# A change to a kernel

A Trainium2 kernel in raw Bass. Each change is traced through the code before it is run; then its result is given, and at the end why.

## The inputs

From the reference program:

~~~python
D_MODEL = 1024
BATCH = 1
SEQ = 256
DEPTH = 2
HEAD_DIM = 64
QBLOCK = 128
ROPE_THETA = 10000.0
PLE_DIM = 256
LN_EPS = 1e-5
RMS_EPS = 1e-6
NEG = -1e30
BIG = 1e30
A_HEADS = 8
IDX_HEADS = 8
IDX_DIM = 64
DSA_TOPK_MAX = 256
B_HEADS = 8
CMP_LEN = 32
CMP_STRIDE = 16
SEL_LEN = 32
SEL_BLOCKS_MAX = 8
WINDOW = 512
C_HEADS = 16
FORGET_BIAS_INIT = 3.0
N_EXPERTS = 64
TOP_K = 8
N_GROUPS = 8
TOPK_GROUPS = 4
D_EXPERT = 256
ROUTED_SCALE = 2.5
EXPERT_BLOCK = 256
N_EVEN = (DEPTH + 1) // 2
N_ODD = DEPTH // 2
ALPHA = (2.0 * DEPTH) ** 0.25
BETA = (8.0 * DEPTH) ** -0.25
MIX_A = A_HEADS * HEAD_DIM
MIX_B = B_HEADS * HEAD_DIM
MIX_EVEN = MIX_A + MIX_B
MIX_ODD = C_HEADS * HEAD_DIM
EVEN_SPLITS = (MIX_A, HEAD_DIM, HEAD_DIM, IDX_HEADS * IDX_DIM, IDX_DIM, IDX_HEADS, MIX_B, 6 * HEAD_DIM, 3 * B_HEADS)
EVEN_COLS = sum(EVEN_SPLITS)
ODD_SPLITS = (MIX_ODD, MIX_ODD, MIX_ODD, C_HEADS)
ODD_COLS = sum(ODD_SPLITS)
kernel_name = 'hybrid_dsa_nsa_fox_moe_trunk'
~~~

The reference program's inputs, by name, type and shape:

~~~text
x: float32 [1, 256, 1024]
p: float32 [2, 1, 256, 256]
ev_w_in: float32 [1, 1024, 2144]
ev_b_gate: float32 [1, 24]
ev_cmp_pos_k: float32 [1, 32, 64]
ev_cmp_w1_k: float32 [1, 2048, 64]
ev_cmp_w2_k: float32 [1, 64, 64]
ev_cmp_pos_v: float32 [1, 32, 64]
ev_cmp_w1_v: float32 [1, 2048, 64]
ev_cmp_w2_v: float32 [1, 64, 64]
ev_w_o: float32 [1, 1024, 1024]
od_w_in: float32 [1, 1024, 3088]
od_b_f: float32 [1, 16]
od_w_o: float32 [1, 1024, 1024]
ln1_g: float32 [2, 1024]
ln1_b: float32 [2, 1024]
ln2_g: float32 [2, 1024]
ln2_b: float32 [2, 1024]
router_w: float32 [2, 1024, 64]
router_bias: float32 [2, 64]
exp_w1: float32 [2, 64, 1024, 256]
exp_w3: float32 [2, 64, 1024, 256]
exp_w2: float32 [2, 64, 256, 1024]
sh_w1: float32 [2, 1024, 256]
sh_w3: float32 [2, 1024, 256]
sh_w2: float32 [2, 256, 1024]
ple_w_gate: float32 [2, 1024, 1024]
ple_w_proj: float32 [2, 256, 1024]
ple_norm_g: float32 [2, 1024]
~~~

## The kernel

This version passes the check below. Parts that the changes do not touch are left out, as marked.

~~~python
from contextlib import ExitStack
import numpy as np
import concourse.bass as bass
from concourse import mybir
ALU = mybir.AluOpType
ACT = mybir.ActivationFunctionType
F32 = mybir.dt.float32
F32R = mybir.dt.float32r
BF16 = mybir.dt.bfloat16
AX_X = mybir.AxisListType.X
P = 128
D = 1024
DC = D // P
SEQ = 256
NT = SEQ // P
DEPTH = 2
# ... lines 17 to 22 left out
ALPHA = (2.0 * DEPTH) ** 0.25
# ... lines 24 to 41 left out
ODD_COLS = 3 * D + FOX_HEADS
# ... lines 43 to 48 left out
PIECE = 512
# ... lines 50 to 94 left out
def build_trunk(nc, a, out):
    with ExitStack() as ctx:
# ... lines 97 to 99 left out
        def sem(name):
            if name not in sems:
                sems[name] = ctx.enter_context(nc.semaphore(name))
            return sems[name]
        ps = ctx.enter_context(nc.psum_tensor("ps", [P, 8, 512], F32))
        ring = sb("ring", RING, SLOT)
        const = sb("const", C_END)
        x_tok = sb("x_tok", NT, D)
        xT = sb("xT", DC, SEQ)
# ... lines 109 to 113 left out
        y_hi = nc.alloc_sbuf_tensor_at("y_hi", [P, D], F32R, offset=qkT_at)
        y_lo = nc.alloc_sbuf_tensor_at("y_lo", [P, D], F32R, offset=qkT_at + 4 * D)
        x_lo = nc.alloc_sbuf_tensor_at("x_lo", [P, NT, D], F32R, offset=qkT_at + 8 * D)
        hT = qkT[:, 16, :].rearrange("p (f n) -> p f n", f=2)
        roped = sb("roped", NT, 2048)
# ... lines 119 to 123 left out
        x_hi = nc.alloc_sbuf_tensor_at("x_hi", [P, NT, D], F32R, offset=xT_at)
# ... lines 125 to 127 left out
        o_tok = sb("o_tok", NT, D)
        gb_row = sb("gb_row", 2, D)
# ... lines 130 to 140 left out
        scores = roped[:, :, :].rearrange("p t n -> p (t n)").rearrange("p (u n) -> p u n", u=4)
        cmp_w1 = o_tok[:, :, :].rearrange("p t n -> p (t n)").rearrange("p (l f) -> p l f", l=CMP_LEN)
        h_silu_all = roped[:, 0, 0:512]
        h_all = roped[:, 0, 512:1024]
# ... lines 145 to 153 left out
        v_fox = proj[:, :, :].rearrange("p t n -> p (t n)")[:, 0:NT * D].rearrange("p (t n) -> p t n", t=NT)
# ... lines 155 to 157 left out
        aug_q = proj_flat[:, NT * D:NT * D + 8 * SEQ].rearrange("p (h n) -> p h n", h=8)
# ... lines 159 to 166 left out
        h_silu = roped[:, 0, 1536:1792]
        h_exp = roped[:, 0, 1792:2048]
# ... lines 169 to 171 left out
        chosen = roped[:, 1, 0:128].rearrange("p (t n) -> p t n", t=NT)
        place = roped[:, 1, 128:256].rearrange("p (t n) -> p t n", t=NT)
        gates_over = roped[:, 1, 256:384].rearrange("p (t n) -> p t n", t=NT)
# ... lines 175 to 209 left out
        proj_pieces = {
            0: [(512, 1024), (1024, 1536), (1536, 2048), (2048, EVEN_COLS), (0, 512)],
            1: [(3 * D, ODD_COLS)] + [(c, c + PIECE) for c in range(0, 3 * D, PIECE)],
# ... lines 213 to 215 left out
        for L in range(DEPTH):
# ... lines 217 to 219 left out
            for n, (c0, c1) in enumerate(proj_pieces[L % 2]):
                static_item([piece(w_in, c0, c1)], ("proj_mm", L, n))
            for n in range(2):
                static_item([piece_by_head(w_o, n * PIECE, (n + 1) * PIECE)], ("wo_mm", L, n))
# ... lines 224 to 227 left out
            static_item([((0, 2 * D), (2, D), a["ple_w_proj"][L].rearrange("(p c) n -> p c n", c=2))], ("ple_mm", L, 0))
            for n in range(2):
                static_item([piece(a["ple_w_gate"][L], n * PIECE, (n + 1) * PIECE)], ("ple_mm", L, 1 + n))
        def release_value(rel):
# ... lines 232 to 240 left out
            return sem(f"ple_mm{L}"), NT * 2 + n if n else NT
        loaded, down_loaded_at = [], []
        total, down_total = [0] * RING, [0] * RING
        for k, (parts, (_, _, e)) in enumerate(items):
# ... lines 245 to 262 left out
        def ffn_views(slot):
            w1 = ring[:, slot, 0:UP_N].rearrange("p (c f) -> p c f", c=DC)
            w3 = ring[:, slot, UP_N:2 * UP_N].rearrange("p (c f) -> p c f", c=DC)
            w2 = ring[:, slot, DOWN0:DOWN0 + 2 * D].rearrange("p (c n) -> p c n", c=2)
            return w1, w3, w2
        def by_f(h, t):
            return h.rearrange("p (f n) -> p f n", f=2)[:, :, t * P:(t + 1) * P]
        QKT_BATCHES = [((5, 6, 7, 8), 0), ((9,), 2), ((10, 11, 12, 13), 0), ((4,), 2), ((14, 15), 3), ((0, 1, 2, 3), 5)]
        def proj_bank(j, t):
            return 6 + t if j == 4 else 4 + (2 * j + t) % 4
        def rope_views(t, src, n, dst):
            to = o_tok if src == QA else roped
            if src == KS:
                return (proj[:, t, KS:KS + 4 * HD].rearrange("p (n q h k) -> p n q h k", n=2, q=2, h=2)[:, :, 0],
                        roped[:, t, dst * HD:(dst + 4) * HD].rearrange("p (n q h k) -> p n q h k", n=2, q=2, h=2)[:, :, 0],
                        const[:, C_COS + 32 * t:C_COS + 32 * t + 32], const[:, C_SIN + 32 * t:C_SIN + 32 * t + 32])
            return (proj[:, t, src:src + n * HD].rearrange("p (n h k) -> p n h k", n=n, h=2),
                    to[:, t, dst * HD:(dst + n) * HD].rearrange("p (n h k) -> p n h k", n=n, h=2),
                    const[:, C_COS + 32 * t:C_COS + 32 * t + 32], const[:, C_SIN + 32 * t:C_SIN + 32 * t + 32])
        def rope(eng, step, src, dst, cs, sn, tmp, rows_=P):
            n = src.shape[1]
            c = cs.unsqueeze(1).unsqueeze(1)
            s = sn.unsqueeze(1).to_broadcast([rows_, n, 32])
            tmp = tmp[0:rows_, 0:n * 32].rearrange("p (n k) -> p n k", n=n)
            step(eng.tensor_tensor(tmp, src[:, :, 1, :], s, ALU.mult))
            step(eng.tensor_tensor(dst, src, c.to_broadcast([rows_, n, 2, 32]), ALU.mult))
            step(eng.tensor_tensor(dst[:, :, 0, :], dst[:, :, 0, :], tmp, ALU.subtract))
            step(eng.tensor_tensor(tmp, src[:, :, 0, :], s, ALU.mult))
            return eng.tensor_tensor(dst[:, :, 1, :], dst[:, :, 1, :], tmp, ALU.add)
        UNITS = {0: [(what, t, g) for what, t in (("sel", 0), ("win", 0), ("sel", 1), ("dsa", 0), ("win", 1), ("dsa", 1))
                     for g in range(2)],
                 1: [("fox", t, g) for t in range(NT) for g in range(4)]}
        FIRST_UNIT = (0, len(UNITS[0]))
        OUTS = {0: [(7, 0, 3, 4), (6, 0, 7, 0), (7, 1, 9, 4), (6, 1, 11, 0)],
                1: [(6, 0, 1, 0), (7, 0, 3, 4), (6, 1, 5, 0), (7, 1, 7, 4)]}
        CMP_STEP = (6, 12)
        FIRST_SCORES = (1, 2)
# ... lines 300 to 305 stand in the diff
            return [4 * g + 2 * j + parity for parity in range(2) for j in range(2)]
        @block.sync
        def _(sp):
            rows_of = "(p c) f -> p (c f)"
            def up_load(slot, w1, w3):
                gate_load(slot, w1)
                lin_load(slot, w3)
            def gate_load(slot, w1):
                sp.dma_start(ring[:, slot, 0:UP_N], w1.rearrange(rows_of, c=DC)).then_inc(w1_loaded[slot], 16)
            def lin_load(slot, w3):
                sp.dma_start(ring[:, slot, UP_N:2 * UP_N], w3.rearrange(rows_of, c=DC)).then_inc(w_loaded[slot], 16)
            def down_load(slot, w2):
                sp.dma_start(ring[:, slot, DOWN0:DOWN0 + 2 * D], w2.rearrange(rows_of, c=2)).then_inc(down_loaded[slot], 16)
            def ffn_load(slot, w1, w3, w2):
                up_load(slot, w1, w3)
                down_load(slot, w2)
            def over_load(L, e):
                up = rows_of
                done = sem(f"over_loaded{L}")
                sp.dma_start(ring[:, 0, 0:UP_N], a["exp_w1"][L, e].rearrange(up, c=DC)).then_inc(done, 16)
                sp.dma_start(ring[:, 0, UP_N:2 * UP_N], a["exp_w3"][L, e].rearrange(up, c=DC)).then_inc(done, 16)
                sp.dma_start(ring[:, 0, DOWN0:DOWN0 + 2 * D], a["exp_w2"][L, e].rearrange(up, c=2)).then_inc(done, 16)
            sp.dma_start(x_tok[:, 0, :], a["x"][0, 0:P, :]).then_inc(sem("x_loaded0"), 16)
            sp.dma_start(ident, a["const"][:, C_ID:C_ID + P]).then_inc(sem("ident_loaded"), 16)
            for L in range(DEPTH):
                k = first_item[L]
                e0 = shared_item[L] + 1
                end = e0 + NE + 3
                while k < end:
                    if k == e0 + UNROLL:
                        def two_slots(s, c0, c1):
                            return ring[:, s:s + 2, c0:c1] if s + 1 < RING else ring[:, s::1 - RING, c0:c1]
                        with sp.Fori(1, NE // UNROLL) as i:
                            for u in range(0, UNROLL, 2):
                                s = (e0 + u) % RING
                                two = bass.ds(i * UNROLL + u, 2)
                                sp.wait_ge(sem("exp_gate"), i * 2 + (L * PAIRS + u // 2 - 1))
                                sp.dma_start(two_slots(s, 0, UP_N), a["exp_w1"][L, two].rearrange("e (p c) f -> p e (c f)", c=DC))\
                                  .then_inc(w1_loaded[s], 16)
                                sp.wait_ge(sem("exp_up"), i * 2 + (L * PAIRS + u // 2 - 1))
                                sp.dma_start(two_slots(s, UP_N, 2 * UP_N), a["exp_w3"][L, two].rearrange("e (p c) f -> p e (c f)", c=DC))\
                                  .then_inc(w_loaded[s], 16)
                                sp.wait_ge(sem("exp_down"), i * 2 + (L * PAIRS + u // 2 - 1))
                                sp.dma_start(two_slots(s, DOWN0, DOWN0 + 2 * D), a["exp_w2"][L, two].rearrange("e (p c) f -> p e (c f)", c=2))\
                                  .then_inc(down_loaded[s], 16)
                        k = e0 + NE
                        sp.wait_ge(sem("over_flag"), L + 1)
                        flag = sp.value_load(over_int[0:1, 0:1], min_val=0, max_val=1)
                        with sp.If(flag > 0):
                            sp.wait_ge(sem("exp_down"), (L + 1) * PAIRS)
                            over_load(L, 0)
                            with sp.Fori(1, NE) as e:
                                sp.wait_ge(sem(f"over_added{L}"), e)
                                over_load(L, e)
                            sp.wait_ge(sem(f"over_added{L}"), NE)
                        continue
                    if k >= RING:
                        sp.wait_ge(*release_value(items[k - RING][1]))
                    parts = items[k][0]
                    if parts == "shared":
                        ffn_load(k % RING, a["sh_w1"][L], a["sh_w3"][L], a["sh_w2"][L])
                    elif parts == "expert":
                        e = k - e0
                        ffn_load(k % RING, a["exp_w1"][L, e], a["exp_w3"][L, e], a["exp_w2"][L, e])
                    elif k == 0:
                        (_, (c, n), src), = parts
                        for c0 in (0, 2):
                            sp.dma_start(slot_view(k, n, c)[:, c0:c0 + 2, :], src[:, c0:c0 + 2, :]).then_inc(sem(f"first_rows{c0}"), 16)
                        sp.dma_start(x_tok[:, 1, :], a["x"][0, P:SEQ, :]).then_inc(sem("x_loaded1"), 16)
                        sp.dma_start(slot_view(k, n, c)[:, DC // 2:DC, :], src[:, DC // 2:DC, :]).then_inc(w_loaded[0], 16)
                    else:
                        for (lo, hi), (c, n), src in parts:
                            sp.dma_start(slot_view(k, n, c), src).then_inc(w_loaded[k % RING], 16)
                    if k == 0:
# ... lines 380 to 390 stand in the diff
            pool.wait_ge(w_loaded[1], loaded[1])
            pool.dma_start(bgate[:, :], a["ev_b_gate"][0].partition_broadcast(P)).then_inc(sem("bias_loaded"), 16)
            pool.dma_start(fox_b[:, :], a["od_b_f"][0].partition_broadcast(P)).then_inc(sem("bias_loaded"), 16)
            pe_t = qkT[:, 16, 0:2 * HD]
            pool.dma_start(pe_t[0:CMP_LEN, 0:HD], a["ev_cmp_pos_k"][0]).then_inc(sem("cmp_loaded"), 16)
            pool.dma_start(pe_t[0:CMP_LEN, HD:2 * HD], a["ev_cmp_pos_v"][0]).then_inc(sem("cmp_loaded"), 16)
            pool.dma_start(cmp_w1[0:HD], a["ev_cmp_w1_k"][0].rearrange("(l d) f -> d l f", d=HD)).then_inc(sem("cmp_loaded"), 16)
            pool.dma_start(cmp_w1[HD:P], a["ev_cmp_w1_v"][0].rearrange("(l d) f -> d l f", d=HD)).then_inc(sem("cmp_loaded"), 16)
            pool.wait_ge(sem("small_zero"), 1)
            pool.dma_start(small[0:HD, 0:HD], a["ev_cmp_w2_k"][0]).then_inc(sem("cmp_loaded"), 16)
            pool.dma_start(small[0:HD, HD:2 * HD], a["ev_cmp_w2_v"][0]).then_inc(sem("cmp_loaded"), 16)
            def load_layer(L):
                if L == 0:
                    pool.wait_ge(sem("proj_mm0"), NT)
                else:
                    pool.wait_ge(sem("router_mm"), NT * L)
                    pool.wait_ge(sem("router_dve"), NT * L)
                    pool.wait_ge(sem(f"pT_tp{L - 1}"), NT)
                pool.dma_start(router_w[:, :, :], a["router_w"][L].rearrange("(p c) n -> p c n", c=DC)).then_inc(sem("layer_loaded"), 16)
                pool.dma_start(router_b[:, :], a["router_bias"][L].partition_broadcast(P)).then_inc(sem("layer_loaded"), 16)
                pool.dma_start(p_tok[:, :, :], a["p"][L, 0].rearrange("(t p) n -> p t n", p=P)).then_inc(sem("layer_loaded"), 16)
                load_rows(L, 0)
            def load_rows(L, n):
                g, b = (("ln1_g", "ln1_b"), ("ln2_g", "ln2_b"), ("ple_norm_g", "ple_norm_g"))[n]
                if 3 * L + n:
                    pool.wait_ge(sem("gb_used"), NT * (3 * L + n))
                pool.dma_start(gb_row[:, 0, :], a[g][L].partition_broadcast(P)).then_inc(sem("gb_loaded"), 16)
                pool.dma_start(gb_row[:, 1, :], a[b][L].partition_broadcast(P)).then_inc(sem("gb_loaded"), 16)
            load_layer(0)
            steps = [0]
            def step(ins):
# ... lines 422 to 425 left out
            for n, (src, heads, dst) in enumerate(((KA, 1, 8), (QB, 8, 20), (KS, 2, 28), (QA, 8, 0))):
# ... lines 427 to 433 left out
                ins.then_inc(sem("roped"), 1)
                pool.wait_ge(sem("roped"), n + 1)
            for L in range(DEPTH):
                if L:
                    load_layer(L)
                for v, (what, t, g) in enumerate(UNITS[L % 2]):
# ... lines 440 to 461 left out
        def _(pe):
# ... lines 463 to 469 left out
            def wait_chunk(j, t, c):
                if c == 0 and t == 0:
                    pe.wait_ge(sem("xT_half"), j + 1)
                elif c == (DC // 2 if t == 0 else 0):
                    wait_tile("xT", j, t)
# ... lines 475 to 478 left out
            def unit_scores(L, u):
# ... lines 480 to 483 left out
                for j in range(2):
                    heads = [(unit_slots(g)[2 * half + j], slice(HD * half, HD * half + HD),
# ... lines 486 to 507 left out
            def attention(L):
# ... lines 509 to 511 left out
                for u in range(U + 4):
                    if L == 0 and u == 5:
                        pe.wait_ge(sem("roped"), 4)
# ... lines 515 to 545 left out
                    if u >= 4:
                        v = u - 4
                        what, t, g = units[v]
                        bank = out_bank(what, g)
                        pe.wait_ge(sem("pT_copied"), B + v + 1)
                        if t and (bank, t) not in opened:
                            n = [e[0:2] for e in OUTS[L]].index((bank, 0))
                            pe.wait_ge(sem("oT_act" if n % 2 == 0 else "oT_dve"), 2 * L + n // 2 + 1)
                        probs = pT[:, v % 2, 0:4 * (t + 1) * P].rearrange("p (s c k) -> p s c k", s=4, c=t + 1)
                        first = (bank, t) not in opened
                        opened.add((bank, t))
                        c0 = (2 * g % 4) * P
                        for c in range(t + 1):
                            if what == "fox":
                                for j in range(2):
                                    for half in range(2):
                                        h = unit_slots(g)[2 * half + j]
                                        ins = pe.matmul(ps[half * HD:(half + 1) * HD, bank, c0 + j * P:c0 + (j + 1) * P],
                                                        v_fox[:, c, h * HD:(h + 1) * HD], probs[:, 2 * half + j, c, :],
                                                        start=first and c == 0 and j == 0, stop=c == t, skip_group_check=True)
                            else:
                                for half in range(2):
                                    ins = pe.matmul(ps[half * HD:(half + 1) * HD, bank, c0:c0 + 2 * P],
# ... lines 569 to 585 left out
            def transpose_pairs(m):
                blocks, bank = QKT_BATCHES[m]
                for n, b in enumerate(blocks):
                    for t in range(NT):
                        ins = pe.transpose(ps[:, bank + n // 2, (n % 2) * SEQ + t * P:(n % 2) * SEQ + (t + 1) * P],
                                           (o_tok if b < 4 else roped)[:, t, b * P:(b + 1) * P], ident)
                ins.then_inc(sem("qkT_tp"), 1)
            def wo(L, t, n, chunks):
# ... lines 594 to 596 left out
                w = slot_view(k, PIECE, DC)
                for c in chunks:
                    ins = pe.matmul(ps[:, 2 * t + n, :], xT[:, c, t * P:(t + 1) * P], w[:, c, :],
# ... lines 600 to 602 left out
            for L in range(DEPTH):
                if L % 2 == 0:
# ... lines 605 to 607 left out
                    def project_first():
                        c0, c1 = proj_pieces[0][0]
                        w = slot_view(0, c1 - c0, DC)
                        def chunks(t, first, last):
                            for c in range(first, last):
                                ins = pe.matmul(ps[:, 4 + t, 0:c1 - c0], xT[:, c, t * P:(t + 1) * P],
# ... lines 614 to 621 left out
                        wait_tile("xT", 3 * L, 0)
# ... lines 623 to 628 left out
                        wait_tile("xT", 3 * L, 1)
# ... lines 630 to 633 left out
                    def index_scores(batch):
                        if batch == 0:
                            pe.wait_ge(sem("qkT_copied"), 2)
                        for n in range(4 * batch, 4 * batch + 4):
                            t, h = n // HEADS, n % HEADS
                            r = slice(HD * (h % 2), HD * (h % 2) + HD)
# ... lines 640 to 651 left out
                    def compressed_hidden(part):
                        if part == 0:
                            pe.wait_ge(sem("cmp_blk"), 1)
                        for l in range(8 * part, 8 * part + 8):
                            for half in range(2):
                                r = slice(HD * half, HD * half + HD)
# ... lines 658 to 673 left out
                    def project_tile(j, t, between=()):
# ... lines 675 to 681 left out
                        for c in range(DC):
                            ins = pe.matmul(ps[:, proj_bank(j, t), 0:c1 - c0], xT[:, c, t * P:(t + 1) * P],
# ... lines 684 to 717 left out
                    pe.wait_ge(sem("roped"), 3)
# ... lines 719 to 723 left out
                else:
                    kf, kq = first_item[L], first_item[L] + 1
                    pe.wait_ge(sem(f"ple_out{L - 1}"), 2)
                    transpose_tile(x_tok, 0)
                    for t in range(NT):
# ... lines 729 to 732 left out
                        for c in range(DC):
                            wait_chunk(3 * L, t, c)
                            ins = pe.matmul(ps[:, 6, t * FOX_HEADS:(t + 1) * FOX_HEADS], xT[:, c, t * P:(t + 1) * P],
                                            w[:, c, :], start=(c == 0), stop=(c == DC - 1))
                        ins.then_inc(sem(f"proj_mm{L}"), 1)
                        w = slot_view(kq, PIECE, DC)
                        for b in range(4):
                            if b == 2 and t == 0:
                                pe.wait_ge(sem(f"ple_out{L - 1}"), 4)
                                transpose_tile(x_tok, 1)
                            for c in range(DC):
                                ins = pe.matmul(ps[:, b // 2, (b % 2) * SEQ + t * P:(b % 2) * SEQ + (t + 1) * P],
                                                w[:, c, b * P:(b + 1) * P], xT[:, c, t * P:(t + 1) * P],
# ... lines 746 to 748 left out
                    for j in range(1, 4):
                        k = first_item[L] + 1 + j
                        wait_item(pe, k)
                        w = slot_view(k, PIECE, DC)
                        for half in range(2):
                            if j >= 2:
                                pe.wait_ge(sem(f"proj_t{half}_{L}"), j - 1)
                            for b in range(2):
                                for c in range(DC):
                                    ins = pe.matmul(ps[:, (2 * j + half) % 4, b * SEQ:(b + 1) * SEQ],
                                                    w[:, c, (2 * half + b) * P:(2 * half + b + 1) * P], xT[:, c, :],
# ... lines 760 to 766 left out
                    for j in range(2):
                        k = first_item[L] + 5 + j
                        wait_item(pe, k)
                        w = slot_view(k, PIECE, DC)
                        for t in range(NT):
# ... lines 772 to 776 left out
                            for c in range(DC):
                                if last and c % 4 == 0:
                                    unit_scores(L, c // 4)
                                ins = pe.matmul(ps[:, 4 + 2 * j + t, :], xT[:, c, t * P:(t + 1) * P],
# ... lines 781 to 786 left out
                def up_all(slot):
                    w1, w3, _ = ffn_views(slot)
                    for b, w in enumerate((w1, w3)):
                        for f in range(2):
                            for c in range(DC):
                                ins = pe.matmul(ps[:, 4 + b, f * SEQ:(f + 1) * SEQ], w[:, c, f::2],
                                                xT[:, c, :], start=(c == 0), stop=(c == DC - 1))
                    return ins
                def up_tile(slot, t, between):
                    w1, w3, _ = ffn_views(slot)
                    for b, w in enumerate((w1, w3)):
                        if b == 1 and t == 0:
                            between()
                        for f in range(2):
                            for c in range(DC):
                                ins = pe.matmul(ps[:, 4 + t, (2 * b + f) * P:(2 * b + f + 1) * P], w[:, c, f::2],
                                                xT[:, c, t * P:(t + 1) * P], start=(c == 0), stop=(c == DC - 1))
                    return ins
                def down_all(slot, tiles=range(NT)):
                    _, _, w2 = ffn_views(slot)
                    for t in tiles:
                        for half in range(2):
                            for f in range(2):
                                ins = pe.matmul(ps[:, 2 * t + half, :], h_all[:, f * SEQ + t * P:f * SEQ + (t + 1) * P],
                                                w2[:, f, half * PIECE:(half + 1) * PIECE], start=(f == 0), stop=(f == 1))
                    return ins
                def router(t, L=L):
# ... lines 814 to 816 left out
                    for c in range(DC):
                        ins = pe.matmul(ps[:, 6 + t, 0:NE], xT[:, c, t * P:(t + 1) * P], router_w[:, c, :],
# ... lines 819 to 825 left out
                wait_tile("xT", 3 * L + 1, 0)
                up_tile(ks % RING, 0, between).then_inc(sem("shared_up"), 1)
                wait_tile("xT", 3 * L + 1, 1)
# ... lines 829 to 842 left out
                def gather(o, j, bank=0, halves=(0, 1)):
                    if j == 0:
                        pe.wait_ge(sem("sel_built"), o + (O0 + 1))
                    for c in halves:
                        for t in range(NT):
                            for part in (x_hi, x_lo):
                                ins = pe.matmul(ps[:, bank + c, :], part[:, t, (2 * j + c) * P:(2 * j + c + 1) * P], sel[:, t, :],
# ... lines 850 to 852 left out
                def sel_transpose(m, o, u, first=False):
# ... lines 854 to 857 left out
                    own = slice(u * P, u * P + P)
                    for t in range(NT):
                        pe.transpose(ps[:, 3, t * HD:(t + 1) * HD].bitcast(BF16), sel_bf[:, t, own], ident_bf)
                    for t in range(NT):
                        cols = slice(2 * m, 2 * m + 2) if isinstance(m, int) else bass.ds(2 * m, 2)
                        ins = pe.matmul(ps[:, 3, SEQ:SEQ + 6], sel_bf[:, t, own], gates_bf[:, t, :, cols],
# ... lines 864 to 891 left out
                def exp_down(m, par, first, by_half=False):
# ... lines 893 to 899 left out
                    for half in range(2):
                        for f in range(2):
                            for b in range(2):
                                ins = pe.matmul(ps[b * SLOTS:(b + 1) * SLOTS, 4 + half, :],
                                                hT[:, f, b * SLOTS:(b + 1) * SLOTS],
                                                views[b][:, f, half * PIECE:(half + 1) * PIECE], start=(f == 0), stop=(f == 1))
# ... lines 906 to 908 left out
                def scatter(m, t, par, first, bank=6):
                    if t == 0:
                        pe.wait_ge(sem("y_split"), m + (M0 + 1))
                    if bank == 0:
# ... lines 913 to 915 left out
                    for half in range(2):
                        for part in (y_hi, y_lo):
                            ins = pe.matmul(ps[:, bank + half, :], selT[:, par, t * P:(t + 1) * P],
                                            part[:, half * PIECE:(half + 1) * PIECE],
                                            start=(part is y_hi), stop=(part is y_lo))
                    ins.then_inc(sem("scattered"), 1)
                def pe_step(m, o, odd, u, gather_next=True, selT_next=True, scatter_last=True, first=False):
# ... lines 923 to 932 left out
                    if scatter_last:
                        scatter(m - 1, 1, 1 - par, False, bank=6 if gather_next else 0)
# ... lines 935 to 938 left out
                gather(0, 0, bank=4)
                pe.wait_ge(sem("shared_added"), NT * L + 1)
                gather(0, 1, bank=0)
                pe.wait_ge(sem("xe_copied"), 4 * O0 + 1)
                gather(0, 2, bank=4)
                pe.wait_ge(sem("xe_copied"), 4 * O0 + 2)
                gather(0, 3, bank=0)
# ... lines 946 to 967 left out
                for half in range(2):
# ... lines 969 to 972 left out
                    for t, bank in ((0, 6), (1, 2)):
                        for part in (y_hi, y_lo):
                            ins = pe.matmul(ps[:, bank + half, :], selT[:, 1, t * P:(t + 1) * P],
                                            part[:, half * PIECE:(half + 1) * PIECE],
# ... lines 977 to 981 left out
                    for t in range(NT):
                        for c in range(DC):
                            ins = pe.transpose(ps[:, 2 * t + c // 4, (c % 4) * P:(c % 4 + 1) * P], x_tok[:, t, c::DC], ident)
                    ins.then_inc(sem(f"over_xT_tp{L}"), 1)
                    pe.wait_ge(sem(f"over_xT{L}"), 1)
                    with pe.Fori(0, NE) as e:
                        pe.wait_ge(sem(f"over_loaded{L}"), 48 * e + 48)
                        up_all(0).then_inc(sem(f"over_up{L}"), 1)
                        pe.wait_ge(sem(f"over_h{L}"), e + 1)
                        down_all(0).then_inc(sem(f"over_down{L}"), 1)
                    pe.wait_ge(sem(f"over_added{L}"), NE)
                kp = ks + 1 + NE
                pe.wait_ge(sem("pT_done"), L + 1)
                wait_item(pe, kp)
                w = slot_view(kp, D, 2)
                for t in range(NT):
                    if t == 1:
                        pe.wait_ge(sem("y_added"), 2 * (M0 + PAIRS) - 1)
                    for half in range(2):
                        for c in range(2):
                            ins = pe.matmul(ps[:, 4 + 2 * t + half, :], ple_pT[:, c, t * P:(t + 1) * P],
                                            w[:, c, half * PIECE:(half + 1) * PIECE], start=(c == 0), stop=(c == 1))
                    ins.then_inc(sem(f"ple_mm{L}"), 1)
                pe.wait_ge(sem("ln2_out"), NT * L + 1)
                transpose_tile(x_tok, 0)
                for t in range(NT):
                    for n in range(2):
                        if n == 1 and t == 0:
                            pe.wait_ge(sem("ln2_out"), NT * L + 2)
                            transpose_tile(x_tok, 1)
# ... lines 1012 to 1023 stand in the diff
                if t == 0:
                    act.wait_ge(sem("xT_tp_half"), count // NT + 1)
                    act.activation(xT[:, 0:4, 0:P], ps[:, 0, :].rearrange("p (c n) -> p c n", c=4),
                                   ACT.Copy).then_inc(sem("xT_half"), 1)
                act.wait_ge(sem("xT_tp"), count + t + 1)
                c0 = 4 if t == 0 else 0
                act.activation(xT[:, c0:c0 + 4, t * P:(t + 1) * P],
                               ps[:, 2 * t + c0 // 4, :].rearrange("p (c n) -> p c n", c=4),
                               ACT.Copy).then_inc(sem(name), 1)
            def attention(L):
                units = UNITS[L % 2]
                U, B = len(units), FIRST_UNIT[L]
                for u in range(U + 4):
                    if u < U:
                        what, t, g = units[u]
                        K = n_keys(t)
                        act.wait_ge(sem("sc_max"), B + u + 1)
                        if u >= 4:
                            act.wait_ge(sem("unit_tp"), B + u - 3)
                        for s in range(4):
                            ins = act.activation(scores[:, u % 4, s * K:(s + 1) * K],
                                                 ps[:, 2 * (u % 2) + s // 2, (s % 2) * K:(s % 2 + 1) * K],
                                                 ACT.Exp, bias=neg_max[:, u % 2, s:s + 1],
                                                 accum_out=denom[:, u % 8, s:s + 1])
                        ins.then_inc(sem("sc_exp"), 1)
                    if L == 0 and u == 0:
                        act.wait_ge(sem("gate_z"), 1)
                        act.activation(gate_sig, gate_sig, ACT.Exp, scale=-1.0).then_inc(sem("gate_e"), 1)
                        act.wait_ge(sem("cmp_sub"), 1)
                        act.activation(cmp_s, cmp_s, ACT.Exp).then_inc(sem("cmp_e"), 1)
# ... lines 1054 to 1058 left out
                    for n, (bank, t, last, c0) in enumerate(OUTS[L]):
                        if n % 2 == 0 and u == last + 4:
                            act.wait_ge(sem("pv_mm"), B + last + 1)
                            act.activation(xT[:, c0:c0 + 4, t * P:(t + 1) * P],
                                           ps[:, bank, :].rearrange("p (c n) -> p c n", c=4), ACT.Copy).then_inc(sem("oT_act"), 1)
            def copy_pairs(m, scale=1.0):
                blocks, bank = QKT_BATCHES[m]
                n = len(blocks)
                act.wait_ge(sem("qkT_tp"), m + 1)
                act.activation(qkT[:, blocks[0]:blocks[0] + n, :],
                               ps[:, bank:bank + 2, :].rearrange("p b (c n) -> p (b c) n", c=2)[:, 0:n, :],
# ... lines 1070 to 1076 left out
            for L in range(DEPTH):
# ... lines 1078 to 1080 left out
                if L % 2 == 0:
# ... lines 1082 to 1097 left out
                    def duplicate(name, need, src):
                        act.wait_ge(sem(name), need)
                        if src == 28:
                            two = roped[:, :, src * HD:(src + 4) * HD].rearrange("p t (n q d) -> p t n q d", n=2, q=2)
                            act.activation(two[:, :, :, 1], two[:, :, :, 0], ACT.Copy).then_inc(sem("dup"), 1)
                            return
                        act.activation(roped[:, :, (src + 1) * HD:(src + 2) * HD], roped[:, :, src * HD:(src + 1) * HD],
# ... lines 1105 to 1115 left out
                    duplicate("roped", 1, 8)
                    index_relu(2)
                    duplicate("roped", 3, 28)
# ... lines 1119 to 1128 left out
                else:
# ... lines 1130 to 1139 left out
                    for j in range(2):
                        act.wait_ge(sem(f"proj_mm{L}"), NT + 8 + 2 * j + 1)
                        act.activation(v_fox[:, 0, j * PIECE:(j + 1) * PIECE], ps[:, 4 + 2 * j, :], ACT.Copy)\
# ... lines 1143 to 1166 left out
                def xe_copy(o, odd, j, bank=0):
# ... lines 1168 to 1170 left out
                    act.activation(xe_two(odd, 2 * j), ps[:, bank:bank + 2, :], ACT.Copy).then_inc(sem("xe_copied"), 1)
# ... lines 1172 to 1181 left out
                def selT_copy(m, par):
# ... lines 1183 to 1188 left out
                    for b in range(2):
                        rows_b = slice(b * SLOTS, (b + 1) * SLOTS)
# ... lines 1191 to 1198 left out
                def y_high_by_half(m):
                    act.wait_ge(sem("scattered"), 2 * m + 2 * M0)
                    act.wait_ge(sem("down_half"), L + 1)
                    act.activation(y_hi[:, 0:PIECE], ps[:, 4, :], ACT.Copy).then_inc(sem("y_high_half"), 1)
                    act.wait_ge(sem("exp_down"), m + (M0 + 1))
                    act.activation(y_hi[:, PIECE:D], ps[:, 5, :], ACT.Copy).then_inc(sem("y_high"), 1)
# ... lines 1205 to 1215 left out
                for j in range(4):
                    xe_copy(0, True, j, bank=0 if j % 2 else 4)
                selT_copy(0, 0)
                for u in range(4):
                    act_step(u, 0, True, u)
                with act.Fori(0, OCTETS // 2 - 1) as i:
                    for n in range(2):
                        for u in range(4):
                            act_step(8 * i + (4 * n + 4 + u), 2 * i + (n + 1), n == 1, u)
                act.wait_ge(sem(f"pT_tp{L}"), NT)
                act.activation(ple_pT, ps[:, 0, :], ACT.Copy).then_inc(sem("pT_done"), 1)
                for u in range(3):
                    act_step(PAIRS - 4 + u, OCTETS - 1, False, u, gather_next=False)
                act.wait_ge(sem("over_flag"), L + 1)
                flag = act.value_load(over_int[0:1, 0:1], min_val=0, max_val=1)
                act_step(PAIRS - 1, OCTETS - 1, False, 3, gather_next=False, selT_next=False)
                with act.If(flag > 0):
                    act.wait_ge(sem(f"over_xT_tp{L}"), 1)
                    for t in range(NT):
                        ins = act.activation(xT[:, :, t * P:(t + 1) * P],
                                             ps[:, 2 * t:2 * t + 2, :].rearrange("p b (c n) -> p (b c) n", c=4), ACT.Copy)
                    ins.then_inc(sem(f"over_xT{L}"), 1)
                    with act.Fori(0, NE) as e:
                        act.wait_ge(sem(f"over_up{L}"), e + 1)
                        act.activation(h_silu_all, ps[:, 4, :], ACT.Silu).then_inc(sem(f"over_silu{L}"), 1)
                rsqrt_guess()
                copy_T("xT_act", tp, 0)
                rsqrt_guess()
                for t in range(NT):
                    act.wait_ge(sem(f"ple_mm{L}"), t + 1)
                    act.activation(roped[:, t, 0:D], ps[:, 4 + 2 * t:6 + 2 * t, :], ACT.Square,
                                   accum_out=ple_ss[:, t:t + 1]).then_inc(sem("ple_sq"), 1)
                copy_T("xT_act", tp, 1)
                tp += NT
# ... lines 1250 to 1260 stand in the diff
            rs_count = [0]
            chain = sem("dve_step")
            def seq(ins):
                step[0] += 1
                ins.then_inc(chain, 1)
                dve.wait_ge(chain, step[0])
            def copy_T(name, count):
                for t in range(1, NT):
                    dve.wait_ge(sem("xT_tp"), count + t + 1)
                    dve.tensor_copy(xT[:, 4:8, t * P:(t + 1) * P],
                                    ps[:, 2 * t + 1, :].rearrange("p (c n) -> p c n", c=4))\
                       .then_inc(sem(name), 1)
            def topk_round(n):
                t = n // 8
                K = n_keys(t)
                s = selbias[:, t, 0:K]
                causal = const[:, C_CAUSAL + SEQ - K:C_CAUSAL + SEQ]
                if n % 8 == 0:
                    seq(dve.scalar_tensor_tensor(s, s, IDX_SCALE, causal, ALU.mult, ALU.add))
                seq(dve.max(best8, s))
                seq(dve.match_replace(s, best8, s, TAKEN))
                if n % 8 == 7:
                    seq(dve.tensor_scalar(s, s, TAKEN, 1.0, ALU.is_equal, ALU.subtract))
                    dve.scalar_tensor_tensor(selected_bf[t], s, -NEG, causal, ALU.mult, ALU.add).then_inc(sem("selected"), 1)
            def branch_gates():
                dve.wait_ge(sem("gate_e"), 1)
                seq(dve.tensor_scalar(gate_sig, gate_sig, 1.0, None, ALU.add))
                seq(dve.reciprocal(gate_sig, gate_sig))
            def cmp_probs():
                dve.wait_ge(sem("cmp_e"), 1)
                seq(dve.tensor_reduce(cmp_m, cmp_all, AX_X, ALU.add))
# ... lines 1292 to 1306 left out
            def attention(L):
                units = UNITS[L % 2]
                U, B = len(units), FIRST_UNIT[L]
                for u in range(U + 4):
# ... lines 1311 to 1344 left out
                    for n, (bank, t, last, c0) in enumerate(OUTS[L]):
                        if n % 2 == 1 and u == last + 4:
                            dve.wait_ge(sem("pv_mm"), B + last + 1)
                            dve.tensor_copy(xT[:, c0:c0 + 4, t * P:(t + 1) * P],
                                            ps[:, bank, :].rearrange("p (c n) -> p c n", c=4)).then_inc(sem("oT_dve"), 1)
# ... lines 1350 to 1357 left out
            def layer_norm(L, which, other):
                j = 3 * L + which - 1
                summed = x_tok if which == 1 else y_acc
                for t in range(NT):
                    for half in range(2):
                        xs = summed[:, t, half * PIECE:(half + 1) * PIECE]
# ... lines 1364 to 1378 left out
            for L in range(DEPTH):
# ... lines 1380 to 1384 left out
                if L % 2 == 0:
# ... lines 1386 to 1392 left out
                    def compressed_blocks():
# ... lines 1394 to 1397 left out
                        for half in range(2):
                            rows_l = slice(half * CMP_STRIDE, (half + 1) * CMP_STRIDE)
# ... lines 1400 to 1464 left out
                else:
# ... lines 1466 to 1489 left out
                    for j in range(2):
# ... lines 1491 to 1493 left out
                        dve.tensor_copy(v_fox[:, 1, j * PIECE:(j + 1) * PIECE], ps[:, 4 + 2 * j + 1, :])\
# ... lines 1495 to 1544 left out
                def one_hot(dst, o):
                    cols = slice(8 * o, 8 * o + 8) if isinstance(o, int) else bass.ds(8 * o, 8)
                    for t in range(NT):
                        ins = dve.tensor_tensor(dst[:, t, :].rearrange("p (e s) -> p e s", e=8),
                                                place[:, t, cols].unsqueeze(2).to_broadcast([P, 8, SLOTS]),
# ... lines 1550 to 1574 left out
                def add_y(m, t, bank=6):
# ... lines 1576 to 1578 left out
                    dve.tensor_tensor(y_acc[:, t, :], ps[:, bank:bank + 2, :].rearrange("p b n -> p (b n)"), y_acc[:, t, :], ALU.add)\
# ... lines 1580 to 1587 left out
                def y_low_by_half(m):
                    dve.wait_ge(sem("y_high_half"), L + 1)
                    dve.tensor_tensor(y_lo[:, 0:PIECE], ps[:, 4, :], y_hi[:, 0:PIECE], ALU.subtract).then_inc(sem("y_split_half"), 1)
                    dve.wait_ge(sem("y_high"), m + (M0 + 1))
                    dve.tensor_tensor(y_lo[:, PIECE:D], ps[:, 5, :], y_hi[:, PIECE:D], ALU.subtract).then_inc(sem("y_split"), 1)
                def add_last(t, half, bank):
                    ys = y_acc[:, t, half * PIECE:(half + 1) * PIECE]
                    if half == 0:
                        dve.wait_ge(sem("scattered_half"), NT * L + t + 1)
                        seq(dve.tensor_tensor(ys, ps[:, bank + half, :], ys, ALU.add))
                    else:
                        dve.wait_ge(sem("scattered"), 2 * (M0 + PAIRS - 1) + t + 1)
                        dve.tensor_tensor(ys, ps[:, bank + half, :], ys, ALU.add).then_inc(sem("y_added"), 1)
                        dve.wait_ge(sem("y_added"), 2 * (M0 + PAIRS - 1) + t + 1)
                def stats_of(t, half):
                    seq(dve.bn_stats(stats[:, t, half, :], y_acc[:, t, half * PIECE:(half + 1) * PIECE]))
# ... lines 1604 to 1635 left out
                    dve_step(PAIRS - 4 + u, OCTETS - 1, u, build=False, build_bf=False, second=0)
                dve.wait_ge(sem("over_flag"), L + 1)
                flag = dve.value_load(over_int[0:1, 0:1], min_val=0, max_val=1)
                dve_step(PAIRS - 1, OCTETS - 1, 3, build=False, build_bf=False, second=0)
                add_last(0, 0, 6)
                stats_of(0, 0)
                add_last(1, 0, 2)
                add_last(0, 1, 6)
                stats_of(0, 1)
                add_last(1, 1, 2)
                with dve.If(flag > 0):
                    with dve.Fori(0, NE) as e:
                        dve.wait_ge(sem(f"over_silu{L}"), e + 1)
                        dve.tensor_tensor(h_all, h_silu_all, ps[:, 5, :], ALU.mult).then_inc(sem(f"over_h{L}"), 1)
                        dve.wait_ge(sem(f"over_down{L}"), e + 1)
                        for t in range(NT):
                            ins = dve.scalar_tensor_tensor(y_acc[:, t, :], ps[:, 2 * t:2 * t + 2, :].rearrange("p b n -> p (b n)"),
                                                           gates_over[:, t, bass.ds(e, 1)], y_acc[:, t, :], ALU.mult, ALU.add)
                        ins.then_inc(sem(f"over_added{L}"), 1)
                    dve.wait_ge(sem(f"over_added{L}"), NE)
                    for half in range(2):
                        dve.bn_stats(stats[:, 0, half, :], y_acc[:, 0, half * PIECE:(half + 1) * PIECE])                           .then_inc(sem(f"over_added{L}"), 1)
                    dve.wait_ge(sem(f"over_added{L}"), NE + 2)
                layer_norm(L, 2, None)
                copy_T("xT_dve", tp)
                tp += NT
                for t in range(NT):
                    dve.wait_ge(sem("ple_sq"), NT * L + t + 1)
                    rsqrt(ple_ss[:, t:t + 1], 1.0 / D, RMS_EPS)
                    dve.wait_ge(sem("gb_loaded"), 32 * (3 * L + 3))
                    seq(dve.scalar_tensor_tensor(y_acc[:, t, :], ps[:, 4 + 2 * t:6 + 2 * t, :].rearrange("p b n -> p (b n)"),
# ... lines 1667 to 1675 stand in the diff
_INS = ['x', 'p', 'ev_w_in', 'ev_b_gate', 'ev_cmp_pos_k', 'ev_cmp_w1_k', 'ev_cmp_w2_k', 'ev_cmp_pos_v',
        'ev_cmp_w1_v', 'ev_cmp_w2_v', 'ev_w_o', 'od_w_in', 'od_b_f', 'od_w_o', 'ln1_g', 'ln1_b', 'ln2_g', 'ln2_b',
        'router_w', 'router_bias', 'exp_w1', 'exp_w3', 'exp_w2', 'sh_w1', 'sh_w3', 'sh_w2', 'ple_w_gate',
        'ple_w_proj', 'ple_norm_g']
def kernel(**inputs):
    import numpy as _np
    import concourse.bacc as _bacc
    from concourse import mybir as _mybir
    from concourse.bass_utils import run_bass_kernel_spmd as _run
    nc = _bacc.Bacc("TRN2", target_bir_lowering=False, num_devices=1)
    arrays, aps = {}, {}
    for name in _INS + ["const"]:
        v = constant_table() if name == "const" else _np.ascontiguousarray(inputs[name])
        arrays[f"in_{name}_dram"] = v
        aps[name] = nc.dram_tensor(f"in_{name}_dram", v.shape, _mybir.dt.from_np(v.dtype), kind="ExternalInput").ap()
    out = nc.dram_tensor("out_0_dram", (1, SEQ, D), _mybir.dt.float32, kind="ExternalOutput").ap()
    build_trunk(nc, aps, out)
    r = _run(nc, [arrays], core_ids=[0])
    return r.results[0]["out_0_dram"]
~~~

## The check

Each version is built for the chip and then run in the instruction-level simulator with its race detector on. The run must end, and the outputs must be finite and agree with the reference within bounds. A version can fail by a data race, a semaphore race, a deadlock, NaN or inf, wrong values, a read of memory that it has not written, or a refusal by the build. The simulator fills memory that was never written with NaN and refuses most reads of bytes that still belong to an earlier tile.

## Change 1, to the kernel above

~~~diff
--- before.py
+++ after.py
@@ -300,6 +300,9 @@
         def out_bank(what, g):
             return (6 if g < 2 else 7) if what == "fox" else (6 if what == "dsa" else 7)
         BRANCH = {"sel": (20, 28, VS), "win": (20, 30, VW), "dsa": (0, 8, VA)}
+        def gate_parts_of(L, t):
+            cuts = (0, PIECE, 3 * PIECE // 2, D) if L == DEPTH - 1 and t == NT - 1 else (0, PIECE, D)
+            return [slice(a0, a1) for a0, a1 in zip(cuts, cuts[1:])]
         def n_keys(t):
             return (t + 1) * P
         def unit_slots(g):
@@ -380,11 +383,10 @@
                         sp.dma_start(const[:, P:C_END], a["const"][:, P:C_END]).then_inc(sem("const_loaded"), 16)
                     k += 1
             for t in range(NT):
-                for half in range(2):
-                    sp.wait_ge(sem(f"ple_out{DEPTH - 1}"), 2 * t + half + 1)
-                    cols = slice(half * PIECE, (half + 1) * PIECE)
+                for n, cols in enumerate(gate_parts_of(DEPTH - 1, t)):
+                    sp.wait_ge(sem(f"ple_out{DEPTH - 1}"), 2 * t + n + 1)
                     sp.dma_start(out[0, t * P:(t + 1) * P, cols], x_tok[:, t, cols]).then_inc(sem("out_stored"), 16)
-            sp.wait_ge(sem("out_stored"), 32 * NT)
+            sp.wait_ge(sem("out_stored"), 16 * sum(len(gate_parts_of(DEPTH - 1, t)) for t in range(NT)))
         @block.gpsimd
         def _(pool):
             pool.memset(small[:, 0:1024], 0.0).then_inc(sem("small_zero"), 1)
@@ -1012,12 +1014,16 @@
                         if t == 0:
                             wait_item(pe, kp + 1 + n)
                         w = slot_view(kp + 1 + n, PIECE, DC)
-                        for c in range(DC):
-                            if n == 0:
-                                wait_chunk(3 * L + 2, t, c)
-                            ins = pe.matmul(ps[:, 2 * t + n, :], xT[:, c, t * P:(t + 1) * P], w[:, c, :],
-                                            start=(c == 0), stop=(c == DC - 1))
-                        ins.then_inc(sem(f"ple_mm{L}"), 1)
+                        for cols in gate_parts_of(L, t):
+                            if cols.start // PIECE != n:
+                                continue
+                            cols = slice(cols.start - n * PIECE, cols.stop - n * PIECE)
+                            for c in range(DC):
+                                if n == 0:
+                                    wait_chunk(3 * L + 2, t, c)
+                                ins = pe.matmul(ps[:, 2 * t + n, cols], xT[:, c, t * P:(t + 1) * P], w[:, c, cols],
+                                                start=(c == 0), stop=(c == DC - 1))
+                            ins.then_inc(sem(f"ple_mm{L}"), 1)
         @block.scalar
         def _(act):
             def copy_T(name, count, t):
@@ -1250,11 +1256,12 @@
                 rsqrt_guess()
                 rsqrt_guess()
                 for t in range(NT):
-                    for half in range(2):
-                        act.wait_ge(sem(f"ple_mm{L}"), NT + 2 * t + half + 1)
+                    for n, cols in enumerate(gate_parts_of(L, t)):
+                        act.wait_ge(sem(f"ple_mm{L}"), NT + 2 * t + n + 1)
                         act.wait_ge(sem("ple_sq"), NT * (L + 1))
-                        act.activation(roped[:, t, half * PIECE:(half + 1) * PIECE], ps[:, 2 * t + half, :], ACT.Sigmoid)\
-                           .then_inc(sem("ple_sig"), 1)
+                        bank = 2 * t + cols.start // PIECE
+                        act.activation(roped[:, t, cols], ps[:, bank, cols.start % PIECE:cols.start % PIECE + cols.stop - cols.start],
+                                       ACT.Sigmoid).then_inc(sem("ple_sig"), 1)
         @block.vector
         def _(dve):
             step = [0]
@@ -1667,9 +1674,8 @@
                                                  rstd, gb_row[:, 0, :], ALU.mult, ALU.mult))
                     dve.engine_nop().then_inc(sem("gb_used"), 1)
                 for t in range(NT):
-                    for half in range(2):
-                        cols = slice(half * PIECE, (half + 1) * PIECE)
-                        dve.wait_ge(sem("ple_sig"), 2 * NT * L + 2 * t + half + 1)
+                    for n, cols in enumerate(gate_parts_of(L, t)):
+                        dve.wait_ge(sem("ple_sig"), 2 * NT * L + 2 * t + n + 1)
                         seq(dve.tensor_tensor(y_acc[:, t, cols], y_acc[:, t, cols], roped[:, t, cols], ALU.mult))
                         dve.tensor_tensor(x_tok[:, t, cols], x_tok[:, t, cols], y_acc[:, t, cols], ALU.add)\
                            .then_inc(sem(f"ple_out{L}"), 1)
~~~

### Trace

1. The hunks, in order.
- Hunk 1 adds `gate_parts_of(L, t)`, a list of column slices. It is three long only for `L == DEPTH - 1 and t == NT - 1`.
- Hunk 2 (sync queue): output stores per part, the waits on `ple_out1`, and the final count on `out_stored`.
- Hunk 3 (TensorE): the gate matmuls into `ps[:, 2 * t + n, cols]`, reading `w[:, c, cols]`, with one increment of `ple_mm{L}` per part.
- Hunk 4 (ScalarE): the Sigmoid per part, from PSUM into `roped[:, t, cols]`, with waits on `ple_mm{L}` and `ple_sq` and an increment of `ple_sig`.
- Hunk 5 (VectorE): multiply and add per part, with waits on `ple_sig` and an increment of `ple_out{L}`.

2. The slices. PIECE = 512, D = 1024, DEPTH = 2, NT = 2. For (0,0), (0,1) and (1,0) the cuts are (0, 512, 1024), giving [0:512] and [512:1024]. For (1,1) they are (0, 512, 768, 1024), giving [0:512], [512:768] and [768:1024]. Together they cover 0..1023 without overlap. All names used are module constants, and the function is defined before the engine blocks.

3. TensorE counts. `ple_mm1` first receives NT = 2 from the projection loop (`ins.then_inc(sem(f"ple_mm{L}"), 1)` once per t). Next, t=0 n=0 raises it to 3, and t=0 n=1 to 4. At t=1 n=0, only [0:512] has `cols.start // PIECE == 0`, raising it to 5. At t=1 n=1, 512 // 512 = 1 and 768 // 512 = 1, so two groups run, raising it to 6 and then 7. The rebased slices are [0:256] and [256:512], inside the 512-wide slot view and inside one bank. `wait_chunk` stays under `n == 0`, where exactly one part passes the filter, so it runs once per chunk as before.

4. Does any other wait on `ple_mm` break? `release_value` returns `NT * 2 + n if n else NT`, so 5 for n=1 and 6 for n=2. In layer 0 the order is still 3, 4, 5, 6: the last use of the n=0 weights is 5 and of the n=1 weights is 6. In layer 1 the seventh increment is new, but the gate items are the last ones appended, so no later item asks for their slots. That suspicion closes on `if k >= RING: sp.wait_ge(*release_value(items[k - RING][1]))`.

5. ScalarE waits `NT + 2 * t + n + 1`. Layer 1: t=0 gives 3 and 4; t=1 gives 5, 6 and 7. These match step 3. Sources: bank 2, columns 0:512; bank 3, `768 - 512` wide from 512 % 512 = 0, so 0:256; bank 3 from 768 % 512 = 256, so 256:512. The shapes agree with `roped[:, 1, 512:768]` and `[768:1024]`.

6. VectorE waits `2 * NT * L + 2 * t + n + 1`. Layer 0 leaves `ple_sig` at 4. Layer 1 waits for 5, 6, then 7, 8, 9, and ScalarE brings it to 4 + 5 = 9. `ple_out1` reaches 5. The sync queue waits for 1, 2, 3, 4, 5 and stores matching columns; the final wait is 16 * 5 = 80, which the five stores meet only when all have landed. The PE waits on `ple_out{L - 1}` name layer 0's semaphore, still 4 at the end. No deadlock and no ambiguous count appears; each of these semaphores has a single producing engine, `out_stored` apart, whose only shown wait takes the whole sum.

7. Accumulation bits in bank 3. The second group in that bank opens with `start=(c == 0)` on columns 256:512. The Trainium skill's PSUM page says such a matmul clears the bits of the whole 2 KiB bank but leaves the data. Columns 0:256 had their stop at c = 7 and receive no later matmul, so no sum is lost. Numerically the split is sound.

8. Who touches bank 3 between counts 6 and 7? Before the change, bank 3 took one group of eight matmuls, and its reader waited for that group's last matmul. Now matmul c=7 of [0:256] increments `ple_mm1` to 6. The next instructions on TensorE are the eight matmuls of `ps[:, 3, 256:512]`. For n=1 nothing precedes them: `wait_chunk` is guarded by `if n == 0`, and `wait_item` runs only `if t == 0`. So TensorE goes on writing bank 3 at once.

9. ScalarE at that time: `act.wait_ge(sem(f"ple_mm{L}"), NT + 2 * t + n + 1)` with n=1 is satisfied by 6, and `ple_sq` was met earlier. The activation then reads `ps[:, 3, 0:256]` on all 128 partitions. Could something hold it until 7? It follows the Sigmoid of bank 2, released at 5, in queue order. That read takes 512 elements, while TensorE does eight 256-column matmuls to reach 6; nothing makes ScalarE late enough to pass 7. The only later wait, for 7, stands after this read. No semaphore orders the read against the second group's writes in either direction.

10. Do disjoint columns save it? The PSUM page states that TensorE writing and ScalarE reading one bank in the same 32-partition quadrant collide even at disjoint columns, raising `PSUM_COLLISION`, with colliding reads returning wrong data. Both accesses span all four quadrants of bank 3, so neither a different bank nor a different quadrant separates them. The byte ranges are disjoint, so this is a fault by bank and not by address.

11. Does the printed code otherwise respect banks? `y_high_by_half` reads bank 4 after `down_half` while `exp_down` fills bank 5, and `add_last` reads `bank + half` while the other half is written. Attention waits for `oT_act` or `oT_dve` before reopening an output bank. Those early reads fall on whole banks. The new one is the only visible early read that falls inside a bank still being filled.

12. The remaining accesses. `roped[:, 1, 512:768]` is written by ScalarE and read by VectorE only after its own `ple_sig` count. The `y_acc` and `x_tok` slices are read by the store only after `ple_out1`. Between the multiply and the add, `seq` supplies the wait. ScalarE reading PSUM and writing SBUF is legal, and a 256-column moving operand is below the 512 limit. No space grows.

13. Weighing. The counts, slices, weight releases and accumulation all close. One fault remains: in layer 1, tile 1, the Sigmoid of the first 256 columns of bank 3 is released at `ple_mm1` = 6, while TensorE, with no intervening wait, writes columns 256:512 of that bank. The expected first failure is a PSUM bank conflict between TensorE and ScalarE. The residual doubt is whether the check judges this pair by bank or by bytes; by bytes the version would pass.

Verdict before the run: it fails with a data race (chance of passing: 30 in 100).

### Result

The version failed with a data race.

~~~text
PsumBankConflict: PSUM bank conflict (core 0): Activation READ(ps) and the earlier PE WRITE(ps) both use PSUM bank 3, partitions 0-31, and nothing orders them: the earlier instruction is PE instruction #5194 and engine Activation is only synchronized with PE instructions through #5186.
Prior Instruction I-7107 :  PE Matmult out=[dt.float32@ps_set+1792:[[4096, 128], [1, 256]]] in=[dt.float32@ring_set+22272:[[24576, 128], [1, 256]], dt.float32@xT_set+1920:[[2048, 128], [1, 128]]] start_tensor_calc=False stop_tensor_calc=True tile_size=(128, 128) tile_position=(0, 0)  update:S[ple_mm1]++1
Current Instruction I-8279 : ACT Activation wait:S[ple_sq]>=4 out=[dt.float32@roped_set+2560:[[4096, 128], [1, 256]]] in=[dt.float32@ps_set+1536:[[4096, 128], [1, 256]], 0, 1, 0] func=ActivationFunctionType.Sigmoid  update:S[ple_sig]++1
~~~

## Trying a fix

Steps 8 to 10 found this: PE #5194 writes `ps_set+1792` while the Sigmoid reads `ps_set+1536`, both bank 3, ordered only through #5186. The third part needs another bank; bank 0 is free once its own Sigmoid raises `ple_sig` to 5, which keeps the split.

~~~diff
--- before.py
+++ after.py
@@ -304,4 +304,6 @@
             cuts = (0, PIECE, 3 * PIECE // 2, D) if L == DEPTH - 1 and t == NT - 1 else (0, PIECE, D)
             return [slice(a0, a1) for a0, a1 in zip(cuts, cuts[1:])]
+        def gate_bank(t, cols):
+            return 0 if cols.start % PIECE else 2 * t + cols.start // PIECE
         def n_keys(t):
             return (t + 1) * P
@@ -1018,9 +1020,12 @@
                             if cols.start // PIECE != n:
                                 continue
+                            bank = gate_bank(t, cols)
+                            if cols.start % PIECE:
+                                pe.wait_ge(sem("ple_sig"), 2 * NT * L + 1)
                             cols = slice(cols.start - n * PIECE, cols.stop - n * PIECE)
                             for c in range(DC):
                                 if n == 0:
                                     wait_chunk(3 * L + 2, t, c)
-                                ins = pe.matmul(ps[:, 2 * t + n, cols], xT[:, c, t * P:(t + 1) * P], w[:, c, cols],
+                                ins = pe.matmul(ps[:, bank, cols], xT[:, c, t * P:(t + 1) * P], w[:, c, cols],
                                                 start=(c == 0), stop=(c == DC - 1))
                             ins.then_inc(sem(f"ple_mm{L}"), 1)
@@ -1260,5 +1265,5 @@
                         act.wait_ge(sem(f"ple_mm{L}"), NT + 2 * t + n + 1)
                         act.wait_ge(sem("ple_sq"), NT * (L + 1))
-                        bank = 2 * t + cols.start // PIECE
+                        bank = gate_bank(t, cols)
                         act.activation(roped[:, t, cols], ps[:, bank, cols.start % PIECE:cols.start % PIECE + cols.stop - cols.start],
                                        ACT.Sigmoid).then_inc(sem("ple_sig"), 1)
~~~

The read of bank 3 now meets no later write there: columns 768:1024 go to bank 0, columns 256:512, and both engines use `gate_bank`. The new wait for `ple_sig` = 5 orders that write after the Sigmoid of tile 0's first half, which needs only `ple_mm1` = 3 and `ple_sq` = 4, both raised by work issued earlier, so no cycle forms. Counts are unchanged. The left-out lines leave a small doubt about bank 0. Chance of passing: 92 in 100.

The patched version passed the check.

The run confirms that the patch passes; the patched version was not run on a chip. The patch cures the fault and keeps the three parts, but the last group must wait for tile 0's first Sigmoid. "needs only `ple_mm1` = 3 and `ple_sq` = 4" is false: `copy_T("xT_act", tp, 1)` stands ahead, waiting on `xT_tp`. No cycle forms all the same: TensorE runs `transpose_tile(x_tok, 1)` during tile 0, before the new wait. Staying in bank 3 and waiting for `ple_sig` = 8 would also order it.

## Why change 1 failed

The deciding rule is by bank and quadrant, from the message and the Trainium skill's PSUM page: disjoint columns do not separate two engines. Before change 1 each bank held one gate group, signalled by its last matmul, so no later gate group wrote the bank being read. A chip would be exposed too: by that page, accesses that overlap in time raise `PSUM_COLLISION` and corrupt the read.

The trace in hindsight. Steps 8 to 10 decided it. Recounting `ple_mm1` gives 3 to 7 in the gate groups, `ple_sig` 5 to 9 and `out_stored` 80, as traced; the patched version keeps these counts.

One remark is false: step 12 says the store reads slices of `y_acc` and `x_tok`, but the printed `sp.dma_start(out[0, t * P:(t + 1) * P, cols], x_tok[:, t, cols])` reads only `x_tok`; the verdict does not rest on it. Step 9's "nothing makes ScalarE late enough to pass 7" rests on a timing estimate without matmul durations; the missing order alone suffices. Step 11's survey of early reads rests partly on left-out lines, among them the increments of `down_half`.

The result settles step 13's doubt whether the pair is judged "by bank or by bytes": by bank. The trace named no second fault, and the run of the patched version showed none.

To carry over. When a matmul output is split into smaller column groups that are signalled separately, check that the early reader's PSUM bank is not the one the next group writes without a wait. Disjoint columns do not separate two engines in one bank and quadrant.
